# A change to a kernel

A Trainium2 kernel in raw Bass. Each change is traced through the code before it is run; then its result is given, and at the end why.

## The inputs

From the reference program:

~~~python
D_MODEL = 1024
BATCH = 1
SEQ = 256
DEPTH = 1
D_MIX = D_MODEL
ATTN_WIDTH = D_MIX // 2
CONV_WIDTH = D_MIX - ATTN_WIDTH
N_HEADS = 8
HEAD_DIM = ATTN_WIDTH // N_HEADS
CONV_KERNEL = 31
MOBA_BLOCK = 256
MOBA_TOPK = 3
Q_CHUNK = 64
ROPE_THETA = 10000.0
D_FF = -(-8 * D_MODEL // (3 * 256)) * 256
EPS = 1e-6
D_IN = 3 * ATTN_WIDTH + 2 * CONV_WIDTH
DEPTH_2 = 2
CHUNK = 64
HEAD_DIM_2 = 64
D_FF_2 = 2816
Q_BLOCK = 128
DSA_Q_BLOCK = 32
A_HEADS = D_MODEL // (4 * HEAD_DIM_2)
A_VDIM = 2 * HEAD_DIM_2
B_HEADS = D_MODEL // (2 * HEAD_DIM_2)
IDX_HEADS = 8
IDX_DIM = 32
TOPK_MAX = 256
C_HEADS = D_MODEL // HEAD_DIM_2
C_LEFT_CHUNKS = 8
MAX_REL = 256
REL_TABLE = MAX_REL + CHUNK
MIX_WIDTH = A_HEADS * A_VDIM + B_HEADS * HEAD_DIM_2
EVEN_SIZES = (2 * A_HEADS * HEAD_DIM_2, 2 * A_HEADS * HEAD_DIM_2, A_HEADS * A_VDIM,
              B_HEADS * HEAD_DIM_2, B_HEADS * HEAD_DIM_2, B_HEADS * HEAD_DIM_2,
              IDX_HEADS * IDX_DIM, IDX_DIM, IDX_HEADS)
def setup_inputs(seed=0):
    out = dict(first_inputs(seed))
    for name, value in second_inputs(seed + 1).items():
        if name != "x":
            out[name + "_2"] = value
    return out
def setup_inputs(seed=0):
    import zlib
    import numpy as np
    out = dict(_drawn_inputs(seed))
    spreads = {}
    factors = {'q_norm_g': 7.378,
     'k_norm_g': 6.8,
     'even_subln_2': 64.0,
     'odd_rel_bias_2': 4.661,
     'glu_b': 2.872,
     'conv_ln_g': 3.061,
     'norm2_g': 3.788,
     'norm_g_2': 3.266}
    for name, (base, spread) in spreads.items():
        noise = np.random.default_rng([zlib.crc32(name.encode()), seed]).standard_normal(out[name].shape)
        drawn = base * np.exp(spread * noise) if base else spread * noise
        out[name] = __import__('jax').numpy.asarray(drawn.astype(out[name].dtype))
    for name, factor in factors.items():
        out[name] = (out[name] * factor).astype(out[name].dtype)
    return out
~~~

## The kernel

This version passes the check below. Parts that the changes do not touch are left out, as marked.

~~~python
import math
from contextlib import ExitStack
import numpy as np
import concourse.bass as bass
from concourse import mybir
F32 = mybir.dt.float32
F32R = mybir.dt.float32r
ALU = mybir.AluOpType
ACT = mybir.ActivationFunctionType
AX = mybir.AxisListType
P = 128
S = 256
T = S // P
# ... lines 14 to 16 left out
UC = 256
UNIT = KT * UC
IC = (UC + 40) // 2
CHUNKS = FF // UC
HW = 512
# ... lines 22 to 24 left out
TAPS = 31
EPS = 1e-6
# ... lines 27 to 47 left out
def build(nc, a, out, phases):
    stack = ExitStack()
    with stack:
# ... lines 51 to 65 left out
        st = sb("st", [P, 160])
# ... lines 67 to 70 left out
        mean_w = sb("mean_w", [P, P])
# ... lines 72 to 75 left out
        psum = stack.enter_context(nc.psum_tensor("psum", [P, 8, 512], F32))
        bank = [psum[:, i, :] for i in range(8)]
# ... lines 78 to 110 left out
        for ph in phases:
            if ph["kind"] != "mix":
                continue
            if ph["which"] == "first":
                k, q, v = wv(6008, 4, S), wv(7032, 4, S), wv(8056, T, HW)
                V = dict(hpad=wv(2816, 4, S + TAPS - 1), acc=wv(3960, 4, S), sig=wv(0, 4, S), product=wv(4984, 2, 2, S), z=wv(2816, 4, S),
                         sq=g_row.rearrange("p (c s) -> p c s", c=4), inv=[wv(7032 + 512 * g, 512) for g in range(2)],
# ... lines 118 to 131 left out
                def row_scale(h, t):
                    at = root_at(2 * (h // 4) + 1) + 4 * t + h % 4
# ... lines 134 to 136 left out
            elif ph["which"] == "even":
# ... lines 138 to 155 left out
                at = 3 * HW
# ... lines 157 to 204 left out
        tap_added = sem("tap_added")
# ... lines 206 to 222 left out
        ms_ready = sem("ms_ready")
# ... lines 224 to 245 left out
        bank_free = [sem(f"bank_free{i}") for i in range(4)]
# ... lines 247 to 249 left out
        conv_ok = sem("conv_ok")
# ... lines 251 to 253 left out
        side_ok = sem("side_ok")
        setup_done = sem("setup_done")
        mean_ok = sem("mean_ok")
        cen_ok = sem("cen_ok")
        sq4_ok = sem("sq4_ok")
# ... lines 259 to 283 left out
        for ph in phases:
# ... lines 285 to 289 left out
            elif ph["kind"] == "mix":
# ... lines 291 to 293 left out
                n_rope += sum(u[3][0] in ("rope", "tail") for u in ph["units"])
                ph["left"] = []
                for j, u in enumerate(ph["units"]):
# ... lines 297 to 301 left out
                    ph["left"].append(uses[b])
# ... lines 303 to 313 left out
        for ph, following in zip(phases, phases[1:]):
# ... lines 315 to 334 left out
            return (pair_half, ph["half_at"][j]) if j in ph["half_at"] else (unit_used, ph["n0"] + j + 1)
        def rope_bank(r):
            return 6 + r % 2 if r < 4 else 2
        index_bank = (4, 5, 2, 3)
        def half_of(ph, i):
            g, kind, c = i // 4, i % 2, i % 4 // 2
# ... lines 341 to 353 stand in the diff
            def load(n, src, width=UC, by_rows=False, turn=0):
                if n >= RAWS:
                    sp.wait_ge(lo_done, n - RAWS + 1 + SLOTS * turn)
                sp.dma_start(raw_view(n, width, by_rows), src).then_inc(raw_in[n % RAWS], 16)
            for t in range(T):
                sp.dma_start(x_sb[:, t, :], a["x"][0, t * P:(t + 1) * P, :]).then_inc(x_in[t], 16)
            for ph in phases:
                n = ph["n0"]
                if ph["kind"] == "mix":
                    for w, c0, width, _ in ph["units"]:
# ... lines 364 to 373 left out
                elif ph["kind"] == "ffn":
# ... lines 375 to 386 left out
        def _(act):
# ... lines 388 to 398 left out
            def split_to(n):
                while cur[0] < min(n, N_UNITS):
                    split_hi(cur[0], widths.get(cur[0], UC))
                    cur[0] += 1
# ... lines 403 to 409 left out
            def square_mean(out, x, accum):
                nc.scalar.activation(out, x, ACT.Square, scale=D ** -0.5, accum_out=accum).then_inc(sq_done, 1)
                nx(sq_done)
            def edge_stats(ph, t, between=None):
# ... lines 414 to 416 left out
                if ph["take"] == "post":
                    for h in range(2):
# ... lines 419 to 421 left out
                        elif h:
                            act.wait_ge(yg_done, nx(yg_done, 2) - 1)
                        elif t == 0:
# ... lines 425 to 428 left out
                        square_mean(junk[:, t, h * 512:(h + 1) * 512], bank[i], st[:, 4 + i:5 + i])
# ... lines 430 to 463 left out
            def edge(ph):
                if ph["take"] == "input":
# ... lines 466 to 476 left out
                    nc.scalar.activation(tap_col, bank[3][:, 0:4 * TAPS], ACT.Copy).then_inc(params_ok, 1)
# ... lines 478 to 492 left out
            def ffn(ph):
# ... lines 494 to 515 left out
                def last_silu(t):
# ... lines 517 to 520 left out
                    ts = slice(t * UC, (t + 1) * UC)
# ... lines 522 to 547 left out
            def keep_rope(role, b):
# ... lines 549 to 554 left out
                elif role[0] != "tail":
                    src = src.rearrange("p (a s) -> p a s", a=2)
                nc.scalar.activation(role[2], src, ACT.Copy).then_inc(rope_kept, 1)
            def keep_unit(ph, j):
                act.wait_ge(*item_done(ph, j))
                b = ph["bank"][j]
                nc.scalar.activation(ph["units"][j][3][1], bank[b][:, :].rearrange("p (a s) -> p a s", a=2), ACT.Copy)\
                    .then_inc(bank_free[b], 1)
            def keep_pt(L, h):
                act.wait_ge(pt_done, L["h0"] + h + 1)
                if h >= 2:
                    act.wait_ge(o_done, L["h0"] + h - 1)
                nc.scalar.activation(pt_buf[:, h % 2, :], bank[5][:, 0:384], ACT.Copy).then_inc(pt_kept, 1)
# ... lines 568 to 575 left out
            def exps(L, h):
                act.wait_ge(nmax_ok, L["h0"] + h + 1)
                if h >= 2:
                    act.wait_ge(pt_done, L["h0"] + h - 1)
                for t, (lo, hi) in enumerate(((0, 128), (128, 384))):
                    c = 2 * h + t
                    nc.scalar.activation(p_buf[:, h % 2, lo:hi], s_buf[:, h % 2, lo:hi], ACT.Exp, scale=-1.0,
                                         bias=L["nmax"][:, c:c + 1], accum_out=L["sum"][:, c:c + 1]).then_inc(p_done, 1)
            def mix_first(ph):
# ... lines 585 to 587 left out
                def gate(j):
                    act.wait_ge(unit_used, n0 + j + 1)
                    b, i = ph["bank"][j], units[j][3][1]
                    for c in range(2):
                        ct = 2 * i + c
                        ins = nc.scalar.activation(V["sig"][:, ct, :], bank[b][:, c * S:(c + 1) * S], ACT.Sigmoid,
                                                   bias=p_col[:, GLU_B + 4 + ct:GLU_B + 5 + ct])
# ... lines 595 to 611 stand in the diff
                def square(j):
                    act.wait_ge(unit_used, n0 + j + 1)
                    r = seen.get(id(qsq_ok), 0)
                    if r:
                        act.wait_ge(qsq_read, r)
                    nc.scalar.activation(qsq, bank[ph["bank"][j]][:, :], ACT.Square).then_inc(qsq_ok, 1)
# ... lines 618 to 621 left out
                taps(2)
                split_to(5)
                taps(2)
                gate(2)
                taps(2)
                split_to(6)
                taps(2)
                split_to(7)
                taps(3)
                square(4)
                split_to(8)
                taps(2)
                split_to(9)
                square(5)
                taps(2)
                keep_rope(units[4][3], 7)
                taps(1)
                split_to(10)
                square(6)
                taps(2)
                keep_rope(units[5][3], 7)
                taps(1)
                split_to(11)
                keep_unit(ph, 7)
                exps(L, 0)
                act.wait_ge(lam_sum, 1)
                nc.scalar.activation(st[:, 22:24], st[:, 20:22], ACT.Exp).then_inc(lam_exp, 1)
                taps(2)
                exps(L, 1)
                keep_rope(units[6][3], 7)
                keep_pt(L, 0)
                taps(1)
                square(8)
                keep_pt(L, 1)
                taps(1)
                exps(L, 2)
                exps(L, 3)
# ... lines 659 to 687 stand in the diff
                    act.wait_ge(z_ok, g + 1)
                    for ct in range(2 * g, 2 * g + 2):
                        nc.scalar.activation(V["z"][:, ct, :], V["z"][:, ct, :], ACT.Silu, scale=p_col[:, LN_G + ct:LN_G + ct + 1],
                                             bias=p_col[:, LN_B + ct:LN_B + ct + 1]).then_inc(swish_ok, 1)
                    act.wait_ge(swish_ok, 2 * g + 2)
                    nc.scalar.activation(t_hi[:, 4 + 2 * g:6 + 2 * g, :], V["z"][:, 2 * g:2 * g + 2, :], ACT.Copy).then_inc(t_hi_ok, 1)
                split_to(ph["after"] + 1)
            def mix_even(ph):
# ... lines 696 to 705 left out
                def squares(g):
                    act.wait_ge(o_done, L["h0"] + 4 * g + 4)
                    for t in range(T):
                        for q in range(2):
                            i = 32 + 4 * g + 2 * t + q
                            nc.scalar.activation(V["oa1"][g][:, t, q * P:(q + 1) * P], L["o"](4 * g + 2 * q, t), ACT.Square, scale=P ** -0.5,
                                                 accum_out=st[:, i:i + 1]).then_inc(qsq_ok, 1)
# ... lines 713 to 720 left out
                keep_unit(ph, 4)
# ... lines 722 to 724 left out
                exps(L, 0)
                exps(L, 1)
# ... lines 727 to 729 left out
                exps(L, 2)
                exps(L, 3)
                kept(6)
                keep_unit(ph, 7)
                split_to(n0 + 12)
                keep_mixed(L, 1)
                exps(L, 4)
                exps(L, 5)
# ... lines 738 to 740 left out
                exps(L, 6)
                exps(L, 7)
# ... lines 743 to 747 left out
                keep_unit(ph, 10)
                squares(1)
                split_to(n0 + 15)
                exps(L, 8)
                exps(L, 9)
                group_hi(0, 6)
                keep_pt(L, 8)
                exps(L, 10)
                kept(11)
                keep_pt(L, 9)
                exps(L, 11)
                split_to(n0 + 16)
                kept(12)
                keep_pt(L, 10)
                split_to(n0 + 17)
                keep_unit(ph, 13)
                group_hi(1, 7)
                keep_pt(L, 11)
                exps(L, 12)
                exps(L, 13)
                keep_pt(L, 12)
# ... lines 769 to 789 left out
            def mix_odd(ph):
# ... lines 791 to 812 left out
                for j in range(1, 8):
# ... lines 814 to 823 left out
                    keep_pt(L, 2 * j - 2)
                    split_to(n0 + 10 + j)
                keep_pt(L, 13)
                exps(L, 14)
                exps(L, 15)
                split_to(n0 + 18)
                keep_pt(L, 14)
                keep_pt(L, 15)
                group_hi(3, 7, L)
                split_to(ph["after"] + 3)
            act.dma_start(g_line, phases[0]["g"].unsqueeze(0)).then_inc(line_in, 16)
# ... lines 835 to 837 left out
            for ph in phases:
                if ph["kind"] == "edge":
                    edge(ph)
                elif ph["kind"] == "ffn":
                    ffn(ph)
                elif ph["kind"] == "mix":
                    {"first": mix_first, "even": mix_even, "odd": mix_odd}[ph["which"]](ph)
        @block.gpsimd
        def _(pool):
# ... lines 847 to 851 left out
            nc.gpsimd.memset(mean_w[:, :], 1.0 / HW).then_inc(consts_set, 1)
            pool.wait_ge(consts_set, 2)
            def inv_root(v):
                pool.wait_ge(ms_ready, nx(ms_ready))
                nc.gpsimd.tensor_tensor(v, v, minus_half[:, 0:1].broadcast_to([P, v.shape[1]]), ALU.pow).then_inc(rstd_ready, 1)
            for t in range(T):
                inv_root(st[:, 2 + t:3 + t])
# ... lines 859 to 876 left out
            def scaled(L, h):
                pool.wait_ge(inverse_ok, h // 2 - 3)
                v = L["sum"][:, 2 * h:2 * h + 2]
# ... lines 880 to 882 left out
            for ph in phases:
                if ph.get("take") == "input":
                    pass
                elif ph["kind"] == "edge":
                    for t in range(T):
                        if ph["take"] == "post":
                            inv_root(st[:, 8 + t:9 + t])
                        if ph["g"] is not None:
                            inv_root(st[:, 2 + t:3 + t])
# ... lines 892 to 895 left out
                elif ph["kind"] == "mix" and ph["which"] == "first":
                    V = ph["views"]
                    added, built = [0], [0]
                    acc, product = V["acc"], V["product"]
                    def add(n):
                        for tap in range(added[0] + 1, added[0] + n + 1):
                            pool.wait_ge(tap_made, tap + 1)
                            if tap > 1:
                                pool.wait_ge(tap_added, tap - 1)
# ... lines 905 to 910 stand in the diff
                        added[0] += n
                    def build(n):
                        cols = tap_col.rearrange("p (k c) -> p k c", c=4)
                        for p in range(built[0], built[0] + n):
                            if p >= 2:
                                pool.wait_ge(piece_done, p - 1)
                            ct, lo, hi = PIECES[p]
                            shape = [P, hi - lo, P]
                            nc.gpsimd.tensor_tensor(V["diag"][:, 4 * (p % 2):4 * (p % 2) + hi - lo, :],
                                                    ident[:, :].unsqueeze(1).broadcast_to(shape),
                                                    cols[:, lo:hi, ct:ct + 1].broadcast_to(shape), ALU.mult).then_inc(diag_made, 1)
                        built[0] += n
                    def root(r):
                        inv_root(st[:, root_at(r):root_at(r) + 8])
                    pool.wait_ge(ident_in, 16)
                    pool.wait_ge(params_ok, 2)
                    pool.wait_ge(setup_done, 1)
                    build(2)
                    add(10)
                    root(0)
                    add(3)
# ... lines 932 to 944 stand in the diff
                    if posts:
                        pool.dma_start(g_row[:, :], posts[0]["row"].partition_broadcast(P)).then_inc(grow_in, 16)
                elif ph["kind"] == "mix" and ph["which"] == "even":
                    V, L, r0 = ph["views"], ph["views"]["L"], ph["r0"]
                    inv_root(st[:, 32:36])
                    inv_root(st[:, 36:40])
# ... lines 951 to 954 left out
                elif ph["kind"] == "mix":
# ... lines 956 to 967 left out
        def _(pe):
# ... lines 969 to 1006 left out
            def by_channels_second(n, b):
                wh, wl = w_cols(n)
                pe.wait_ge(hi_done, n + 1)
                for c in range(2):
                    o, cs = bank[b][:, c * S:(c + 1) * S], slice(c * P, (c + 1) * P)
# ... lines 1012 to 1039 left out
            def by_tokens_tile(n, b, t, width=UC, at=None):
# ... lines 1041 to 1043 left out
                at = t * UC if at is None else at
# ... lines 1045 to 1224 left out
            def first_four(ph, b0, b1, width=UC, then=None, ahead=2):
                n0 = ph["n0"]
                for j in range(4):
                    if ph["left"][j] > ph["bank"][0:j + 1].count(ph["bank"][j]):
                        pe.wait_ge(bank_free[ph["bank"][j]], ph["left"][j] - ph["bank"][0:j + 1].count(ph["bank"][j]))
# ... lines 1230 to 1296 left out
            def group_spread(L, lo, b):
                pe.wait_ge(sums_ok, nx(sums_ok))
                for pair in range(2):
                    for t in range(T):
                        for c in range(2):
                            at = 2 * (lo + 2 * pair + c) + t
                            mm = nc.tensor.matmul(bank[b][64 * c:64 * c + 64, pair * S + t * P:pair * S + (t + 1) * P],
                                                     L["sum"][:, at:at + 1].broadcast_to([P, 64]), ident[:, :], start=True, stop=True)
                mm.then_inc(sums_T, 1)
# ... lines 1306 to 1314 left out
            def mix_even(ph):
                V, n0, r0 = ph["views"], ph["n0"], ph["r0"]
                L, units, left = V["L"], ph["units"], ph["left"]
                lo0 = seen[id(t_lo_ok)]
                def tile(u, t):
                    b = ph["bank"][u]
                    if t == 0:
                        pe.wait_ge(bank_free[b], left[u] - 1)
                    first = [v for v in (u, u - 1) if v in ph["pairs"]]
                    if first:
                        mm = by_tokens_pair(n0 + first[0], b, u - first[0], ks=range(4 * t, 4 * t + 4))
                    else:
                        mm = by_tokens_tile(n0 + u, b, t)
                    if t:
                        mm.then_inc(*((pair_half, 1) if u in ph["pairs"] else (unit_used, 2 if first else 1)))
# ... lines 1330 to 1352 left out
                def mixed_out(pair):
                    if pair % 2 == 0:
                        u = (4, 7)[pair // 2]
                        pe.wait_ge(bank_free[ph["bank"][u]], left[u])
                    mixed_values(L, pair)
                def scores(h):
                    if h % 4 == 0:
                        pe.wait_ge(rope_kept, r0 + 4 + h // 2)
                    pair_scores(L, h)
                def turn(h):
                    head_turn(L, h)
                def values(h):
                    if h % 4 == 0:
                        u = (10, 13)[h // 4 - 2]
                        pe.wait_ge(bank_free[ph["bank"][u]], left[u])
                        pe.wait_ge(t_lo_ok, lo0 + h // 4 - 1)
                    at = h % 4 // 2 * S
                    pair_values(L, h, bank[4 + h // 4][:, at:at + S])
                def rows(u, t, rs=range(2)):
                    group_rows(ph, lo0, u, t, rs)
# ... lines 1373 to 1402 left out
                for u in (12, 13):
                    pe.wait_ge(bank_free[ph["bank"][u]], left[u])
# ... lines 1405 to 1427 left out
            def mix_odd(ph):
# ... lines 1429 to 1432 left out
                def half(i, between=None):
                    n, b, g, kind, c = half_of(ph, i)
                    pe.wait_ge(lo_done, n + 1)
                    if i < 3:
                        pe.wait_ge(bank_free[b], ph["left"][ph["bank"].index(b)])
# ... lines 1438 to 1440 left out
                def scores(h):
                    if h == 0:
                        pe.wait_ge(bank_free[3], ph["left"][3])
                    pe.wait_ge(qk_kept, h + 2)
                    pair_scores(L, h)
                def values(h):
                    if h >= 8 and h % 4 == 0:
                        pe.wait_ge(t_lo_ok, lo0 + h // 4 - 1)
                    at = h % 4 // 2 * S
                    pair_values(L, h, bank[6 + h // 4 % 2][:, at:at + S])
                def turn(h):
                    head_turn(L, h)
                def rows(u, t, rs=range(2), hs=range(2)):
                    group_rows(ph, lo0, u, t, rs, hs)
                for j in range(8):
                    half(2 * j, (lambda: turn(2 * j - 3)) if j >= 2 else None)
                    if j >= 1:
                        scores(2 * j - 2)
                    if j >= 2:
                        values(2 * j - 4)
# ... lines 1461 to 1469 left out
                scores(14)
                values(12)
# ... lines 1472 to 1477 left out
                values(14)
# ... lines 1479 to 1486 left out
            def mix_first(ph):
                V, n0, left = ph["views"], ph["n0"], ph["left"]
# ... lines 1489 to 1492 left out
                for j in range(2, 4):
                    if j == 2:
                        pe.wait_ge(params_ok, 2)
                    pe.wait_ge(bank_free[j - 2], left[j] - 1)
                    by_channels(n0 + j, ph["bank"][j])
                lo0 = seen[id(t_lo_ok)]
                def tile(u, t):
                    b = ph["bank"][u]
                    if t == 0:
                        pe.wait_ge(bank_free[b], left[u] - 1)
                    mm = by_tokens_tile(n0 + u, b, t)
                    if t:
                        mm.then_inc(unit_used, 1)
# ... lines 1506 to 1510 left out
                def scores(h):
                    pe.wait_ge(rope_kept, 2 if h < 4 else 4)
                    if h == 4:
                        pe.wait_ge(bank_free[0], left[8])
                    pair_scores(L, h)
                def turn(h):
                    head_turn(L, h)
                def values(h):
                    if h % 4 == 0:
                        u = (7, 9)[h // 4]
                        pe.wait_ge(bank_free[ph["bank"][u]], left[u])
                    at = h % 4 // 2 * S
                    pair_values(L, h, bank[6 + h // 4][:, at:at + S])
                def conv(p):
                    pe.wait_ge(diag_made, p + 1)
                    pe.wait_ge(bank_free[1], left[3])
                    if p == 0:
                        pe.wait_ge(nmax_ok, L["h0"] + 4)
                    ct, lo, hi = PIECES[p]
                    for tap in range(lo, hi):
                        mm = nc.tensor.matmul(bank[3][:, (ct - 2) * S:(ct - 1) * S], V["diag"][:, 4 * (p % 2) + tap - lo, :],
                                              V["hpad"][:, ct, tap:tap + S], start=tap == PE_TAPS[ct].start, stop=tap == TAPS - 1)
                    mm.then_inc(piece_done, 1)
# ... lines 1534 to 1546 stand in the diff
                        turn(0)
                    if i == 9:
                        turn(1)
                        scores(2)
                    if i == 10:
                        values(0)
# ... lines 1553 to 1586 stand in the diff
                rows(1, 0, (0,))
                pe.wait_ge(rstd_ready, ph["rstd"])
                for t in range(T):
                    mm = nc.tensor.matmul(bank[5][:, t * P:(t + 1) * P], st[:, 10 + t:11 + t].broadcast_to([P, P]), ident[:, :],
                                          start=True, stop=True)
                mm.then_inc(spread_ok, 1)
                rows(1, 0, (1,))
# ... lines 1594 to 1601 left out
            for ph in phases:
                if ph["kind"] == "edge":
                    edge(ph)
                elif ph["kind"] == "ffn":
                    ffn(ph)
                elif ph["kind"] == "mix":
                    {"first": mix_first, "even": mix_even, "odd": mix_odd}[ph["which"]](ph)
        @block.vector
        def _(dve):
# ... lines 1611 to 1622 left out
            def split_lo(n, width=UC, turn=0):
                dve.wait_ge(hi_done, n + 1 + turn * SLOTS)
                w = KT * width
                nc.vector.tensor_tensor(w_lo[:, n % SLOTS, 0:w], raw[:, n % RAWS, 0:w], w_hi[:, n % SLOTS, 0:w].bitcast(F32),
                                        ALU.subtract).then_inc(lo_done, 1)
            def split_to(n):
                while cur[0] < min(n, N_UNITS):
                    split_lo(cur[0], widths.get(cur[0], UC))
                    cur[0] += 1
            def split_pieces(n, pieces):
                for i in pieces:
                    dve.wait_ge(hi_done, n + 1)
                    at = slice(i * UNIT // 4, (i + 1) * UNIT // 4)
                    ins = nc.vector.tensor_tensor(w_lo[:, n % SLOTS, at], raw[:, n % RAWS, at], w_hi[:, n % SLOTS, at].bitcast(F32), ALU.subtract)
# ... lines 1637 to 1639 left out
            def edge_x(ph, t, between=None, late=None, early=None):
# ... lines 1641 to 1648 left out
                elif not ending:
                    dve.wait_ge(unit_used, ph["after"])
                def post_gain(h):
                    hv = slice(h * 512, (h + 1) * 512)
                    nc.vector.scalar_tensor_tensor(out=yg[:, t, hv], in0=bank[2 * t + h], scalar=ph["scale"],
                                                   in1=g_row[:, hv], op0=ALU.mult, op1=ALU.mult).then_inc(yg_done, 1)
                if take == "add":
                    for h in range(2):
                        hv = slice(h * 512, (h + 1) * 512)
                        nc.vector.tensor_tensor(x_sb[:, t, hv], bank[2 * t + h], x_sb[:, t, hv], ALU.add).then_inc(x_ready, 1)
                    nx(x_ready, 2)
                elif take == "post":
# ... lines 1661 to 1665 left out
                    nc.vector.tensor_scalar(st[:, 8 + t:9 + t], st[:, 4 + 2 * t:5 + 2 * t], st[:, 5 + 2 * t:6 + 2 * t], EPS,
                                            ALU.add, ALU.add).then_inc(ms_ready, 1)
# ... lines 1668 to 1685 left out
                nc.vector.tensor_scalar(st[:, 2 + t:3 + t], st[:, 12 + 2 * t:13 + 2 * t], st[:, 13 + 2 * t:14 + 2 * t], EPS,
                                        ALU.add, ALU.add).then_inc(ms_ready, 1)
# ... lines 1688 to 1696 left out
            def edge_turned(ph, t):
                if ph["g"] is None:
                    return
                for half in range(2):
                    dve.wait_ge(t_hi_ok, nx(t_hi_ok))
                    ks, ts = slice(4 * half, 4 * half + 4), slice(t * P, (t + 1) * P)
                    nc.vector.tensor_tensor(t_lo[:, ks, ts], bank[ph["xb"][t] + half].rearrange("p (k s) -> p k s", k=4),
                                            t_hi[:, ks, ts].bitcast(F32), ALU.subtract).then_inc(t_lo_ok, 1)
            def input_edge(ph):
                def mean_square(t):
# ... lines 1707 to 1711 left out
                    nc.vector.tensor_scalar(st[:, 2 + t:3 + t], st[:, 12 + 2 * t:13 + 2 * t], st[:, 13 + 2 * t:14 + 2 * t], EPS,
                                            ALU.add, ALU.add).then_inc(ms_ready, 1)
# ... lines 1714 to 1717 left out
                def turned(t, half):
# ... lines 1719 to 1723 left out
                    nc.vector.tensor_tensor(t_lo[:, ks, ts], bank[ph["xb"][t] + half].rearrange("p (k s) -> p k s", k=4),
                                            t_hi[:, ks, ts].bitcast(F32), ALU.subtract).then_inc(t_lo_ok, 1)
# ... lines 1726 to 1741 left out
                nc.vector.tensor_tensor(w_lo[:, 0, h], raw[:, 0, h], w_hi[:, 0, h].bitcast(F32), ALU.subtract).then_inc(half_lo, 1)
# ... lines 1743 to 1745 left out
            def edge(ph):
                if ph["take"] == "input":
# ... lines 1748 to 1751 left out
                    nc.vector.tensor_tensor(w_lo[:, 0, h], raw[:, 0, h], w_hi[:, 0, h].bitcast(F32), ALU.subtract).then_inc(lo_done, 1)
# ... lines 1753 to 1773 left out
            def ffn(ph):
# ... lines 1775 to 1796 left out
                def last_lo(t):
                    dve.wait_ge(prodhi_done, c0 + CHUNKS + t)
                    nc.vector.tensor_tensor(tile_of(f_lo[:, 0, :], t), bank[4 + t][:, 0:S].rearrange("p (c s) -> p c s", c=2),
                                            tile_of(f_hi[:, 0, :], t).bitcast(F32), ALU.subtract).then_inc(prodlo_done, 1)
# ... lines 1801 to 1805 left out
                def first_lo(c):
                    dve.wait_ge(prodhi_done, c0 + 1 + c)
                    nc.vector.tensor_tensor(f_lo[:, c, :], bank[4 + 2 * c][:, :], f_hi[:, c, :].bitcast(F32), ALU.subtract).then_inc(prodlo_done, 1)
# ... lines 1809 to 1828 left out
            def rope_parts(ph, j, tab):
                _, _, width, role = ph["units"][j]
# ... lines 1831 to 1838 left out
                at = UC if role[0] == "tail" else 0
# ... lines 1840 to 1849 left out
                nc.vector.tensor_tensor(s_[:, :, :, hd:dim], x[:, :, :, 0:hd], sin[:, :, :, hd:dim], ALU.mult)\
                    .then_inc(bank_free[b], 1)
                dve.wait_ge(bank_free[b], ph["left"][j])
                return r, c_, s_, qr[:, r % 2, :, :].rearrange("p t (h d) -> p t h d", d=dim)
            def rope_unit(ph, j, tab):
# ... lines 1855 to 1858 left out
                if role[0] == "tail":
                    four = [P, T, 4, role[1]]
                    nc.vector.tensor_tensor(dst[:, :, 0:4, :], c_.broadcast_to(four), s_.broadcast_to(four), ALU.add).then_inc(roped, 1)
# ... lines 1862 to 1877 left out
            def scaled(L, h):
                dve.wait_ge(p_done, 2 * (L["h0"] + h + 1))
                v = L["sum"][:, 2 * h:2 * h + 2]
# ... lines 1881 to 1884 left out
            def sums(L, h, n):
                dve.wait_ge(p_done, 2 * (L["h0"] + h + n))
                v = L["sum"][:, 2 * h:2 * (h + n)]
                nc.vector.reciprocal(v, v).then_inc(inverse_ok, 1)
            def mix_first(ph):
                V, n0 = ph["views"], ph["n0"]
                L = V["L"]
                link(nc.vector.memset(V["hpad"][:, :, 0:TAPS - 1], 0.0))
                at, last, parts = [0], {}, {}
                roots = seen[id(rstd_ready)]
                dve.wait_ge(setup_in[2], 16 * 2)
                def taps(n):
                    for tap, ct in DVE_TAPS[at[0]:at[0] + n]:
                        src, w = V["hpad"][:, ct, tap:tap + S], tap_col[:, 4 * tap + ct:4 * tap + ct + 1]
                        acc = bank[2][:, ct // 2 * S:(ct // 2 + 1) * S]
                        final = (tap + 1, ct) not in DVE_TAPS
                        if tap == 0:
                            ins = nc.vector.tensor_scalar(acc, src, w, p_col[:, DW_B + ct:DW_B + ct + 1], ALU.mult, ALU.add)
                        else:
                            dve.wait_ge(dve_step, last[ct])
                            ins = nc.vector.scalar_tensor_tensor(out=V["acc"][:, ct, :] if final else acc, in0=src, scalar=w, in1=acc,
                                                                 op0=ALU.mult, op1=ALU.add)
                        if final:
                            ins.then_inc(conv_ok, 1)
                        else:
                            last[ct] = step(ins)
                    at[0] += n
                def glu(j):
                    b, i = ph["bank"][j], ph["units"][j][3][1]
                    dve.wait_ge(unit_used, n0 + j + 1)
                    dve.wait_ge(bank_free[b - 1], ph["left"][j - 1])
                    for c in range(2):
                        ct = 2 * i + c
                        ins = nc.vector.scalar_tensor_tensor(
                            out=V["hpad"][:, ct, TAPS - 1:TAPS - 1 + S], in0=bank[b][:, c * S:(c + 1) * S],
                            scalar=p_col[:, GLU_B + ct:GLU_B + ct + 1], in1=V["sig"][:, ct, :], op0=ALU.add, op1=ALU.mult)
                        ins.then_inc(bank_free[b] if c else glu_ok, 1)
                    dve.wait_ge(bank_free[b], ph["left"][j])
                def mean_square(r):
                    dve.wait_ge(qsq_ok, r + 1)
                    nx(qsq_ok)
                    s8 = st[:, root_at(r):root_at(r) + 8]
                    nc.vector.tensor_reduce(s8, qsq.rearrange("p (a d) -> p a d", d=64), AX.X, ALU.add).then_inc(qsq_read, 1)
                    dve.wait_ge(qsq_read, r + 1)
                    nc.vector.tensor_scalar(s8, s8, 1.0 / 64, EPS, ALU.mult, ALU.add).then_inc(ms_ready, 1)
# ... lines 1930 to 1934 left out
                def rope_end(j):
# ... lines 1936 to 1940 left out
                        return
                    dve.wait_ge(rstd_ready, roots + r + 1)
                    per = st[:, root_at(r):root_at(r) + 8].rearrange("p (t h) -> p t h", t=T).unsqueeze(3).broadcast_to([P, T, 4, 64])
                    nc.vector.tensor_tensor(dst, c_, per, ALU.mult).then_inc(roped, 1)
                def rooted_maxima(h):
                    dve.wait_ge(rstd_ready, roots + 2 * (h // 4) + 2)
# ... lines 1947 to 1958 stand in the diff
                rope_sum(4)
                rope_end(4)
                split_to(8)
                mean_square(1)
                rope_begin(5)
                rope_end(5)
                taps(3)
# ... lines 1966 to 1969 left out
                taps(2)
                rooted_maxima(0)
                rope_end(6)
                rooted_maxima(1)
                taps(5)
                split_to(10)
                taps(3)
                rooted_maxima(2)
                rooted_maxima(3)
                taps(2)
                mean_square(3)
                rope_begin(8)
                taps(2)
# ... lines 1983 to 2016 stand in the diff
                split_to(13)
                for g in range(2):
                    cs = slice(4 + 2 * g, 6 + 2 * g)
                    dve.wait_ge(t_hi_ok, nx(t_hi_ok))
                    nc.vector.tensor_tensor(t_lo[:, cs, :], V["z"][:, 2 * g:2 * g + 2, :], t_hi[:, cs, :].bitcast(F32), ALU.subtract)\
                        .then_inc(t_lo_ok, 1)
# ... lines 2023 to 2032 left out
            def take_eight(V):
                for t, (lo, hi) in enumerate(tiles):
                    ins = nc.vector.max(out=st[:, 144 + 8 * t:152 + 8 * t], in_=V["sel"][:, lo:hi])
                link(ins)
                for t, (lo, hi) in enumerate(tiles):
                    ins = nc.vector.match_replace(out=V["sel"][:, lo:hi], in_to_replace=st[:, 144 + 8 * t:152 + 8 * t],
                                                  in_values=V["sel"][:, lo:hi], imm_value=TAKEN)
                link(ins)
            def group_sums(L, lo):
                dve.wait_ge(p_done, 2 * (L["h0"] + lo + 4))
                v = L["sum"][:, 2 * lo:2 * lo + 8]
                nc.vector.reciprocal(v, v).then_inc(sums_ok, 1)
# ... lines 2045 to 2048 left out
            def group_lo(g, b):
                dve.wait_ge(t_hi_ok, nx(t_hi_ok))
                if g < 2:
                    nc.vector.tensor_tensor(f_lo[:, g, :], bank[b][:, :], f_hi[:, g, :].bitcast(F32), ALU.subtract).then_inc(t_lo_ok, 1)
                else:
                    ks = slice(2 * g, 2 * g + 2)
                    nc.vector.tensor_tensor(t_lo[:, ks, :], bank[b].rearrange("p (a s) -> p a s", a=2), t_hi[:, ks, :].bitcast(F32),
                                            ALU.subtract).then_inc(t_lo_ok, 1)
            def mix_even(ph):
# ... lines 2058 to 2060 left out
                def rope_of(u):
                    role = ph["units"][u][3]
                    dve.wait_ge(*item_done(ph, u))
                    one = lambda t: rope[:, t, 0:128].unsqueeze(1).broadcast_to([P, 2, 128])
                    rope_unit(ph, u, rope[:, :, 128:192] if role[1] == 32 else one(role[3]))
                def take(n):
                    for _ in range(n):
                        take_eight(V)
                def mixed(pair):
                    dve.wait_ge(p_done, 2 * (L["h0"] + 2 * pair + 2))
                    first, second = (L["sum"][:, 4 * pair + 2 * c:4 * pair + 2 * c + 2] for c in range(2))
                    link(nc.vector.reciprocal(second, second))
                    link(nc.vector.scalar_tensor_tensor(out=second, in0=first, scalar=st[:, 24:25], in1=second, op0=ALU.mult, op1=ALU.mult))
# ... lines 2074 to 2077 left out
                def firsts(g):
                    rs = L["sum"][:, 8 * g:8 * g + 8].rearrange("p (q c t) -> p q c t", c=2, t=T)[:, :, 0, :]
                    return rs, st[:, 32 + 4 * g:36 + 4 * g].rearrange("p (t q) -> p q t", t=T)
                def head_norm(g):
# ... lines 2082 to 2086 left out
                    v = st[:, 32 + 4 * g:36 + 4 * g]
                    nc.vector.tensor_scalar(v, v, EPS, None, ALU.add).then_inc(ms_ready, 1)
                def head_scale(g):
# ... lines 2090 to 2092 left out
                    link(nc.vector.scalar_tensor_tensor(out=oa[g], in0=bank[6 + g].rearrange("p (a d) -> p a d", d=P), scalar=1.0 - LAMBDA_INIT,
                                                        in1=st[:, 32 + 4 * g:36 + 4 * g].unsqueeze(2).broadcast_to([P, 4, P]),
                                                        op0=ALU.mult, op1=ALU.mult))
                    nc.vector.tensor_tensor(oa[g], oa[g], subln[:, :].unsqueeze(1).broadcast_to([P, 4, P]), ALU.mult).then_inc(o_ready, 1)
# ... lines 2097 to 2217 left out
            nc.vector.memset(st[:, 102:103], 0.0).then_inc(prod_done, 1)
# ... lines 2219 to 2276 left out
~~~

## The check

Each version is built for the chip and then run in the instruction-level simulator with its race detector on. The run must end, and the outputs must be finite and agree with the reference within bounds. A version can fail by a data race, a semaphore race, a deadlock, NaN or inf, wrong values, a read of memory that it has not written, or a refusal by the build. The simulator fills memory that was never written with NaN and refuses most reads of bytes that still belong to an earlier tile.

## Change 1, to the kernel above

~~~diff
--- before.py
+++ after.py
@@ -341,13 +341,13 @@
             return ph["n0"] + 4 + 2 * g + kind, i % 3, g, kind, c
         ACT_CT, ACT_PE, DVE_PE = 1, 3, 2
         SINGLES = 11
-        PE_TAPS = {ACT_PE: range(20, TAPS), DVE_PE: range(27, TAPS)}
+        ACT_TAPS = {ACT_CT: TAPS, ACT_PE: 23}
+        PRODUCTS = SINGLES + ACT_TAPS[ACT_PE]
+        PE_TAPS = {ACT_PE: range(23, TAPS), DVE_PE: range(27, TAPS)}
         PIECES = [(ct, tap, min(tap + 4, TAPS)) for ct in (ACT_PE, DVE_PE) for tap in range(PE_TAPS[ct].start, TAPS, 4)]
-        DVE_TAPS = [(tap, 0) for tap in range(11)]
-        for n in (3, 2, 5, 3, 2, 2, 9, 5, 3, 5, 8):
-            for i in range(n):
-                ct = 0 if i % 2 else 2
-                DVE_TAPS.append((sum(c == ct for _, c in DVE_TAPS), ct))
+        DVE_TAPS = []
+        for ct in map(int, "00000000000" "2022" "202" "20" "20202" "202" "20" "20" "2" "20202" "20" "2020" "02020202020202"):
+            DVE_TAPS.append((sum(c == ct for _, c in DVE_TAPS), ct))
         block = stack.enter_context(nc.Block())
         @block.sync
         def _(sp):
@@ -595,17 +595,17 @@
                     ins.then_inc(bank_free[b], 1)
                 def taps(n):
                     for tap in range(made[0], made[0] + n):
+                        if tap > 2:
+                            act.wait_ge(tap_added, tap - 2)
                         for i, ct in enumerate((ACT_CT, ACT_PE)):
                             at = tap - i * SINGLES
-                            if at < 0:
+                            if not 0 <= at < ACT_TAPS[ct]:
                                 continue
                             src, w = V["hpad"][:, ct, at:at + S], tap_col[:, 4 * at + ct:4 * at + ct + 1]
                             if at == 0:
                                 act.wait_ge(bank_free[1], ph["left"][1 + 2 * i])
                                 ins = nc.scalar.activation(V["acc"][:, ct, :], src, ACT.Identity, scale=w, bias=p_col[:, DW_B + ct:DW_B + ct + 1])
                             else:
-                                if tap > 2 and i == 0:
-                                    act.wait_ge(tap_added, tap - 2)
                                 ins = nc.scalar.activation(V["product"][:, tap % 2, i, :], src, ACT.Copy, scale=w)
                         ins.then_inc(tap_made, 1)
                     made[0] += n
@@ -659,29 +659,32 @@
                 taps(1)
                 keep_pt(L, 2)
                 taps(2)
-                keep_unit(ph, 9)
                 keep_rope(units[8][3], 7)
                 keep_pt(L, 3)
-                taps(3)
+                keep_unit(ph, 9)
+                taps(1)
                 exps(L, 4)
                 exps(L, 5)
+                taps(1)
+                keep_pt(L, 4)
+                exps(L, 6)
                 keep_sums(1, V["inv"][0])
-                keep_pt(L, 4)
-                taps(1)
+                keep_pt(L, 5)
+                exps(L, 7)
                 group_hi(0, 6, scaled=True)
                 taps(1)
-                exps(L, 6)
-                keep_pt(L, 5)
-                exps(L, 7)
                 keep_pt(L, 6)
+                taps(1)
                 keep_pt(L, 7)
-                split_to(12)
+                taps(4)
                 keep_sums(5, V["inv"][1])
                 group_hi(1, 7, scaled=True)
-                split_to(13)
-                act.wait_ge(cen_ok, 1)
-                nc.scalar.activation(V["sq"], V["acc"], ACT.Square).then_inc(sq4_ok, 1)
-                act.wait_ge(sq4_ok, 1)
+                split_to(12)
+                for g in range(2):
+                    act.wait_ge(cen_ok, g + 1)
+                    cts = slice(2 * g, 2 * g + 2)
+                    nc.scalar.activation(V["sq"][:, cts, :], V["acc"][:, cts, :], ACT.Square).then_inc(sq4_ok, 1)
+                act.wait_ge(sq4_ok, 2)
                 nc.scalar.activation(st[:, 150:151], st[:, 20:21], ACT.Silu)
                 split_to(14)
                 for g in range(2):
@@ -905,6 +908,9 @@
                             if tap <= SINGLES:
                                 nc.gpsimd.tensor_tensor(acc[:, ACT_CT, :], acc[:, ACT_CT, :], product[:, tap % 2, 0, :], ALU.add)\
                                     .then_inc(tap_added, 1)
+                            elif tap >= TAPS:
+                                nc.gpsimd.tensor_tensor(acc[:, ACT_PE, :], acc[:, ACT_PE, :], product[:, tap % 2, 1, :], ALU.add)\
+                                    .then_inc(tap_added, 1)
                             else:
                                 nc.gpsimd.tensor_tensor(acc[:, 1::2, :], acc[:, 1::2, :], product[:, tap % 2, :, :], ALU.add)\
                                     .then_inc(tap_added, 1)
@@ -932,13 +938,11 @@
                     root(1)
                     add(3)
                     root(2)
+                    add(6)
+                    root(3)
+                    add(4)
+                    build(1)
                     add(7)
-                    root(3)
-                    add(3)
-                    build(1)
-                    add(1)
-                    build(1)
-                    add(3)
                     pool.wait_ge(rope_T, 4)
                     pool.dma_start(g_pre[:, :], pres[0]["g"].partition_broadcast(P)).then_inc(gpre_in, 16)
                     inv_root(st[:, 10:12])
@@ -1534,13 +1538,10 @@
                 def rows(u, t, rs=range(2)):
                     group_rows(ph, lo0, u, t, rs)
                 turned_after = {4: 4, 6: 5, 8: 6, 11: 8}
-                for i in range(16):
-                    if i < 12:
-                        tile(4 + i // 2, i % 2)
+                for i in range(12):
+                    tile(4 + i // 2, i % 2)
                     if i in turned_after:
                         turned(turned_after[i])
-                    if i >= 12:
-                        conv(i - 12)
                     if i == 7:
                         scores(0)
                     if i == 8:
@@ -1553,34 +1554,38 @@
                         turn(2)
                     if i == 11:
                         turn(3)
-                    if i == 12:
-                        values(2)
-                        scores(4)
-                    if i == 13:
-                        pe.wait_ge(bank_free[1], left[9])
-                        group_spread(L, 0, 1)
-                        turn(4)
-                    if i == 14:
-                        scores(6)
-                        turn(5)
-                    if i == 15:
-                        values(4)
-                        turn(6)
+                scores(4)
+                values(2)
+                conv(0)
+                scores(6)
+                turn(4)
+                pe.wait_ge(bank_free[1], left[9])
+                group_spread(L, 0, 1)
+                turn(5)
+                conv(1)
+                values(4)
+                turn(6)
+                conv(2)
+                turn(7)
                 pe.wait_ge(nmax_ok, L["h0"] + 8)
                 rows(0, 0, (0,))
-                turn(7)
-                rows(0, 0, (1,))
                 values(6)
                 group_spread(L, 4, 5)
-                pe.wait_ge(conv_ok, 2)
-                pe.wait_ge(side_ok, 1)
-                for ct in range(4):
-                    mm = nc.tensor.matmul(bank[4][:, 0:S], mean_w[:, :], V["acc"][:, ct, :], start=ct == 0, stop=ct == 3)
+                rows(0, 0, (1,))
+                for ct in (1, 0, 2, 3):
+                    if ct == 1:
+                        pe.wait_ge(tap_added, TAPS - 1)
+                    elif ct == 0:
+                        pe.wait_ge(conv_ok, 1)
+                    elif ct == 2:
+                        pe.wait_ge(side_ok, 1)
+                    mm = nc.tensor.matmul(bank[4][:, 0:S], mean_w[:, :], V["acc"][:, ct, :], start=ct == 1, stop=ct == 3)
                 mm.then_inc(mean_ok, 1)
                 rows(0, 1)
-                pe.wait_ge(sq4_ok, 1)
                 for t in range(T):
                     for ct in range(4):
+                        if t == 0 and ct % 2 == 0:
+                            pe.wait_ge(sq4_ok, ct // 2 + 1)
                         mm = nc.tensor.matmul(bank[4][:, S + t:S + t + 1], V["sq"][:, ct, t * P:(t + 1) * P], mean_w[:, 0:1],
                                               start=ct == 0, stop=ct == 3)
                 mm.then_inc(var_ok, 1)
@@ -1947,12 +1952,13 @@
                     maxima(L, h)
                 dve.wait_ge(params_ok, 2)
                 glu(1)
+                taps(4)
                 split_to(4)
-                taps(2)
                 split_to(5)
-                taps(9)
+                taps(7)
                 split_to(6)
                 glu(3)
+                taps(4)
                 split_to(7)
                 mean_square(0)
                 rope_begin(4)
@@ -1983,34 +1989,37 @@
                 rope_end(8)
                 group_sums(L, 0)
                 split_to(11)
-                taps(9)
+                taps(1)
                 rooted_maxima(4)
                 rooted_maxima(5)
                 taps(5)
+                rooted_maxima(6)
+                rooted_maxima(7)
+                taps(2)
                 group_scale(L, 4, 6, V["inv"][0])
                 taps(3)
-                rooted_maxima(6)
-                rooted_maxima(7)
+                group_sums(L, 4)
+                taps(1)
                 group_lo(0, 6)
-                taps(5)
-                group_sums(L, 4)
-                taps(8)
+                taps(14)
                 dve.wait_ge(conv_ok, 2)
                 dve.wait_ge(piece_done, len(PIECES))
-                dve.wait_ge(tap_added, TAPS - 1)
+                dve.wait_ge(tap_added, PRODUCTS - 1)
                 nc.vector.tensor_tensor(V["acc"][:, 2:4, :], bank[3][:, :].rearrange("p (a s) -> p a s", a=2), V["acc"][:, 2:4, :], ALU.add)\
                     .then_inc(side_ok, 1)
                 group_scale(L, 8, 7, V["inv"][1])
                 dve.wait_ge(mean_ok, 1)
-                nc.vector.tensor_tensor(V["acc"], V["acc"], bank[4][:, 0:S].unsqueeze(1).broadcast_to([P, 4, S]), ALU.subtract)\
-                    .then_inc(cen_ok, 1)
+                for g in range(2):
+                    cts = slice(2 * g, 2 * g + 2)
+                    nc.vector.tensor_tensor(V["acc"][:, cts, :], V["acc"][:, cts, :], bank[4][:, 0:S].unsqueeze(1).broadcast_to([P, 2, S]), ALU.subtract)\
+                        .then_inc(cen_ok, 1)
                 group_lo(1, 7)
                 split_to(12)
                 dve.wait_ge(var_ok, 1)
                 nc.vector.tensor_scalar(st[:, 10:12], bank[4][:, S:S + T], EPS, None, ALU.add).then_inc(ms_ready, 1)
                 nx(rstd_ready, 5)
                 dve.wait_ge(spread_ok, 1)
-                dve.wait_ge(cen_ok, 1)
+                dve.wait_ge(cen_ok, 2)
                 for g in range(2):
                     nc.vector.tensor_tensor(V["z"][:, 2 * g:2 * g + 2, :], V["acc"][:, 2 * g:2 * g + 2, :],
                                             bank[5][:, 0:S].unsqueeze(1).broadcast_to([P, 2, S]), ALU.mult).then_inc(z_ok, 1)
~~~

### Trace

1. Hunks in order.
- H1: `ACT_TAPS`, `PRODUCTS` new; `PE_TAPS[3]` starts at 23; `DVE_TAPS` comes from a digit string.
- H2: ACT `taps` waits `tap_added` once per tap; range test on `ACT_TAPS`; `product`, `acc`.
- H3: ACT tail reordered, more taps, Square split in two (`cen_ok`, `sq4_ok`).
- H4: Pool `add` gets a branch for `tap >= TAPS` on `acc[:, 3]`.
- H5: Pool `add`/`build` counts (`tap_added`, `diag_made`, `piece_done`).
- H6, H7: PE tail reordered; three `conv` calls into bank 3; mean matmuls into bank 4 in order 1,0,2,3 with new waits; `sq4_ok` waits split.
- H8, H9: DVE `taps` counts; `PRODUCTS - 1`; centring split in two.

2. Constants. `PRODUCTS` = 11 + 23 = 34. Before, PIECES were ct3 (20,24), (24,28), (28,31) and ct2 (27,31). Now they are ct3 (23,27), (27,31) and ct2 (27,31), three in all. Pool: `build(2)` + `build(1)` = 3. PE: `conv(0..2)`, with `start` at tap 23 and tap 27. ct3 writes bank 3 columns 256:512, ct2 columns 0:256. Piece 2's `start` clears the bank's written bits, as the Trainium skill, "PSUM — Partial Sum Buffer", states, but the ct3 group has ended by then and its data remain. ct3 coverage: ACT taps 0..22, PE taps 23..30, each once.

3. ACT tap count. Printed unchanged calls: 2,2,2,2,3,2,2,1,2,1,2,1,1 = 23. The hunk opens with 1 + 2, giving 26. The old tail added 3+1+1 = 31 = TAPS, so the left-out lines 618 to 621 add none. The new tail adds 1+1+1+1+4 = 8, total 34 = PRODUCTS. Tap 11: i=1 has at=0 and writes `acc[:,3]`. Tap 30: at=30 and 19. Taps 31 to 33: i=0 is skipped, i=1 has at=20..22, so `ins` is fresh each time. The hoisted wait covers the slot `tap % 2` in those taps too: tap 31 waits `tap_added >= 29`, and add 29 was the last reader of slot 1.

4. Pool add count. Old: 10+3+3+7+3+1+3 = 30 = TAPS-1. New: 10+3+3+6+4+7 = 33 = PRODUCTS-1. Adds 31 to 33 wait `tap_made >= tap+1` (at most 34) and `tap_added >= tap-1`, and touch only `acc[:,3]` and `product[:, tap%2, 1]`. `acc[:,1]` is final at `tap_added` = 30.

5. DVE_TAPS. Group lengths 11,4,3,2,5,3,2,2,1,5,2,4,14 = 58. Zeros: 11+1+1+1+2+1+1+1+0+2+1+2+7 = 31. Twos: 27, taps 0..26, with PE doing 27..30. Calls: 4,7,4,3,(left out),2,5,3,2,2,1,5,2,3,1,14 = 58 with nothing left out. The old calls were 11, then 3,2,5,3,2,2,9,5,3,5,8, which matches the old tuple, so lines 1966 to 1969 hold no taps. The first ct2 tap (index 11) follows `glu(3)`, which ends in a wait on its own `bank_free`.

6. Which channel raises `conv_ok` first? Before the last group, ct0 has 24 taps and ct2 has 20. The last string "02020202020202" gives ct0 tap 24, ct2 tap 20, and so on. Position 13 is ct0 tap 30, final since (31,0) is absent. Position 14 is ct2 tap 26, final since (27,2) is absent. The Trainium skill, "PSUM — Partial Sum Buffer", states the VectorE queue is strict FIFO, and both increments come from that engine. `conv_ok >= 1` therefore means `acc[:,0]` is written, which PE's `pe.wait_ge(conv_ok, 1)` needs. In the old list ct0 also ended last-but-not-first by a similar margin; that has no bearing here.

7. Mean matmuls. ct1 waits `tap_added >= 30` (step 4). It reads `acc[:,1]` while Pool adds 31 to 33 write only `acc[:,3]`, disjoint bytes. ct2 waits `side_ok`, raised by the DVE add after `conv_ok >= 2`, `piece_done >= 3`, `tap_added >= 33`; ct3 follows the same wait. `start=ct == 1` is the first issued. Between them no other matmul is issued, so the group in bank 4 is unbroken. Could another engine use bank 4 earlier than the old `side_ok` wait allowed? The prior users of bank 4 in this phase are in left-out lines (`pair_scores`, `maxima`); `pe.wait_ge(nmax_ok, L["h0"] + 8)` precedes the group, and no printed DVE or ACT line touches bank 4 before `mean_ok`.

8. Centring and squares. DVE g=0,1 write `acc` halves after `mean_ok`. ACT squares half g after `cen_ok >= g+1`; the other half is disjoint. PE reads `sq` ct0,1 after `sq4_ok >= 1`, and its first write to `bank[4][:, 256]` can then start. Is DVE still reading bank 4? `sq4_ok >= 1` implies only `cen_ok >= 1`. The second subtract, g=1, reads `bank[4][:, 0:S]` on all 128 partitions and raises `cen_ok` to 2. PE waits for that only through `sq4_ok >= 2`, at t=0, ct=2. The matmuls at t=0, ct=0 and ct=1 write `bank[4][:, S:S+1]` with output partitions 0..127 (lhsT is `sq[:, ct, 0:128]`).

9. Does any other wait close it? PE runs `rows(0, 1)` between `mean_ok` and these matmuls. `group_rows` is left out; its arguments `lo0` and u=0 point to `t_lo_ok` for group 0, and DVE's `group_lo(0, 6)` comes before the centring, while `group_lo(1, 7)` comes after it. `rows(0, 0, ...)` already ran before the mean matmuls, so the printed order gives no wait on anything DVE does after the subtracts. ACT before square g=0: `group_hi(1, 7, scaled=True)` depends on `group_scale(L, 8, 7, ...)`, which precedes the subtracts; `split_to(12)` on ACT covers units below 12, and DVE's `split_to(12)` follows ACT's `hi_done`. None of these carries `cen_ok` = 2. In the old code the single subtract finished before `cen_ok` = 1, then `sq4_ok` = 1, which ordered the whole bank-4 read before the PE write. The split removes that edge. The Trainium skill, "PSUM — Partial Sum Buffer", states that a PE write and a VectorE read of one bank and quadrant collide even at disjoint columns.

10. Deadlock check. Pool `build(1)` for p=2 waits `piece_done >= 1` after add 26; `conv(0)` comes early on PE, after `nmax_ok >= h0+4`. ACT tap 29 needs add 27, behind that build, and sits after `group_hi(0, 6)`; `conv(0)` precedes `turn(4)`. `conv(2)` precedes `turn(7)`, and add 26 needs tap 26, issued before `exps(L, 4)`. ACT `keep_unit(ph, 9)` frees bank 1 before PE's `left[9]` wait. `keep_sums(1, ...)` follows `exps(L, 6)`, whose `nmax_ok` comes from `rooted_maxima(6)`, now ahead of `group_scale(L, 4, ...)`. `scores(6)` right after `scores(4)` rests on waits in the left-out `pair_scores`. No printed cycle appears.

11. Weighing. Counts, coverage and semaphore totals agree (steps 2 to 7), and no cycle shows. The one open fault is steps 8 and 9: PE's variance matmuls at t=0, ct 0 and 1 write bank 4 with no semaphore path from DVE's second subtract, which reads that bank. The missing order holds on every schedule, although an actual overlap in time is unlikely since the square takes longer than the subtract. A left-out wait in `group_rows` could close it. The forecast is a PSUM bank conflict reported as a data race.

Verdict before the run: it fails with a data race (chance of passing: 35 in 100).

### Result

The version failed with a data race.

~~~text
PsumBankConflict: PSUM bank conflict (core 0): PE WRITE(psum) and the earlier DVE READ(psum) both use PSUM bank 4, partitions 0-31, and nothing orders them: the earlier instruction is DVE instruction #168 and engine PE is only synchronized with DVE instructions through #167.
Prior Instruction I-8680 : DVE TensorTensor out=[dt.float32@ws_set+4472:[[10128, 128], [1, 512]]] in=[dt.float32@ws_set+4472:[[10128, 128], [1, 512]], dt.float32@psum_set+2048:[[4096, 128], [0, 2], [1, 256]]] op=AluOpType.subtract  update:S[cen_ok]++1
Current Instruction I-3085 :  PE Matmult wait:S[sq4_ok]>=1 out=[dt.float32@psum_set+2304:[[4096, 128], [1, 1]]] in=[dt.float32@mean_w_set:[[128, 128], [1, 1]], dt.float32@g_row_set:[[1024, 128], [1, 128]]] start_tensor_calc=True stop_tensor_calc=False tile_size=(128, 128) tile_position=(0, 0) 
~~~

## Trying a fix

Steps 8 and 9 found it: DVE #168 is the g=1 subtract, and I-3085, writing at 2304 (bank 4, column 256) behind `sq4_ok` >= 1, is ordered only through #167. PE needs both `cen_ok` increments before its first variance write; a wait there keeps the split squares.

~~~diff
--- before.py
+++ after.py
@@ -1585,4 +1585,6 @@
                 for t in range(T):
                     for ct in range(4):
+                        if t == 0 and ct == 0:
+                            pe.wait_ge(cen_ok, 2)
                         if t == 0 and ct % 2 == 0:
                             pe.wait_ge(sq4_ok, ct // 2 + 1)
~~~

PE's first bank 4 write now follows both subtracts, so their reads are ordered before it. The wait needs only `mean_ok`, which PE raised earlier, and DVE places no wait between the two subtracts, so no cycle arises. The increments and their totals are unchanged. The stopped run may have hidden a later fault, in the normalisation or the bank 5 rows that follow, but the printed chain through `var_ok` and `spread_ok` looks sound. Chance of passing: 88 in 100.

The patched version passed the check.

The pass confirms that the missing order was the fault; the patched version was not run on a chip. The patch cures it and keeps the split. It gives up only PE's overlap of its first variance matmuls with the second subtract. Waiting for `sq4_ok` >= 2 there would also close it, with more order. "needs only `mean_ok`" is too narrow: in DVE's queue the subtracts also follow `group_scale(L, 8, 7, V["inv"][1])`, whose body is left out; the pass shows that no deadlock came of it. "PE's first bank 4 write" should say its first variance write: the mean matmuls write bank 4 before both subtracts.

## Why change 1 failed

The rule is the one that step 9 cites: two engines must not use one bank and quadrant unordered, even at disjoint columns. Before the change one subtract and one Square made a single chain, so one count of each covered the whole read.

On a chip, an overlap would raise `PSUM_COLLISION` and could corrupt the mean that VectorE reads; whether the two overlap in time was not run.

The trace in hindsight. The forecast was right: steps 8 and 9 named the exact pair. The message settles their doubt: nothing in the left-out `group_rows` orders PE after #168.

Step 6 is wrong in the "also" of "ct0 also ended last-but-not-first": in the old list ct2 finished at entry 57 and ct0 last at 58, the reverse of the new order.

Step 11's "the square takes longer than the subtract" is unsupported: no printed run timed either instruction.

Steps 7 and 10 rested on left-out `pair_scores` and `maxima`; the patched version keeps that order and passed. Step 10's "`scores(6)` right after `scores(4)`" is inexact: `values(2)` and `conv(0)` stand between them.

To carry over. When an instruction that uses PSUM is split into parts with a count each, check that any later access by another engine to the same bank and quadrant waits, directly or through a chain, for the last part that uses them. Disjoint columns of one bank and quadrant do not separate the two engines.
